# A change to a kernel

A Trainium2 kernel in raw Bass. Each change is traced through the code before it is run; then its result is given, and at the end why.

## The inputs

From the reference program:

~~~python
D_MODEL = 1024
BATCH = 1
SEQ = 256
DEPTH = 2
RMS_EPS = 1e-6
ROPE_THETA = 500000.0
Q_BLOCK = 128
A_HEADS = 8
A_KV_HEADS = 2
A_HEAD_DIM = 64
A_ROT = A_HEAD_DIM // 4
IDX_HEADS = 8
IDX_DIM = 32
IDX_ROT = IDX_DIM // 4
IDX_TOPK_MAX = 256
SC_W = 512
SC_KERNEL = 3
GM_W = 512
GM_GROUPS = 4
GM_GROUP_W = GM_W // GM_GROUPS
GM_CHUNK = 128
M_DINNER = 512
M_HEAD_DIM = 64
M_HEADS = M_DINNER // M_HEAD_DIM
M_GROUPS = 2
M_STATE = 64
M_CONV = 4
M_CHUNK = 128
M_BC = M_GROUPS * M_STATE
M_XBC = M_DINNER + 2 * M_BC
N_BRANCH = 4
BRANCH_W = 512
N_EXPERTS = 16
N_EXPERT_GROUPS = 4
EXPERTS_PER_GROUP = N_EXPERTS // N_EXPERT_GROUPS
TOP_K = 2
D_FF_EXPERT = 512
A_Q = A_HEADS * A_HEAD_DIM
A_KV = A_KV_HEADS * A_HEAD_DIM
IDX_Q = IDX_HEADS * IDX_DIM
IN_SPLITS = (A_Q, A_KV, A_KV, IDX_Q, IDX_DIM, IDX_HEADS,
             SC_W, SC_W, SC_W,
             2 * GM_W,
             M_DINNER, M_XBC, M_HEADS,
             N_BRANCH * D_MODEL)
IN_COLS = sum(IN_SPLITS)
~~~

The reference program's inputs, by name, type and shape:

~~~text
x: float32 [1, 256, 1024]
c: float32 [1, 1024]
positions: int32 [1, 256]
ada_w: float32 [2, 1024, 6144]
ada_b: float32 [2, 6144]
norm1_g: float32 [2, 1024]
w_in: float32 [2, 1024, 9008]
q_norm_g: float32 [2, 64]
k_norm_g: float32 [2, 64]
sc_conv_w: float32 [2, 3, 512]
g_v_norm_g: float32 [2, 512]
g_spatial_w: float32 [2, 4, 128, 128]
g_spatial_b: float32 [2, 4, 128]
m_conv_w: float32 [2, 4, 768]
m_conv_b: float32 [2, 768]
m_dt_bias: float32 [2, 8]
m_a_log: float32 [2, 8]
m_d: float32 [2, 8]
m_norm_g: float32 [2, 512]
w_branch: float32 [2, 4, 512, 1024]
w_out: float32 [2, 1024, 1024]
norm2_g: float32 [2, 1024]
router_w: float32 [1024, 16]
router_bias: float32 [16]
exp_w_gate: float32 [2, 16, 1024, 512]
exp_w_up: float32 [2, 16, 1024, 512]
exp_w_down: float32 [2, 16, 512, 1024]
~~~

## The kernel

This version passes the check below. Parts that the changes do not touch are left out, as marked.

~~~python
import math
from contextlib import ExitStack
import numpy as np
import concourse.bass as bass
from concourse import mybir
F32 = mybir.dt.float32
I32 = mybir.dt.int32
ALU = mybir.AluOpType
ACT = mybir.ActivationFunctionType
AX_X = mybir.AxisListType.X
P = 128
D_MODEL, SEQ, DEPTH = 1024, 256, 2
TT = SEQ // P
KD = D_MODEL // P
W = 512
# ... lines 16 to 21 left out
SC_K, M_K = 3, 4
GG, MH, MP, MG, MN = 4, 8, 64, 2, 64
NE, EG, EPG, FF = 16, 4, 4, 512
CT = W // P
NB = 4
CQ, CK, CV, CQI, CKI, CWI = 0, 512, 640, 768, 1024, 1056
CSB, CSC, CSX, CGU, CGV, CZ, CXBC, CDT, CG = 1064, 1576, 2088, 2600, 3112, 3624, 4136, 4904, 4912
SMALL = AG * AD * 2 + ID + IH + MH
BRANCH_ORDER = (1, 2, 0, 3)
# ... lines 31 to 37 stand in the diff
FILLS = 5 + AROT // 2 + NE + 5
TAKEN = -3e38
RING = 6
UNITS = [(n, h) for n in ("C", "B", "A", "xbc", "gv", "z", "gu", "scc", "scx", "scb") for h in range(2)]
for _i in BRANCH_ORDER:
    for _j in range(2):
        UNITS += [(f"g{_i}{_j}", 0), (f"g{_i}{_j}", 1), (f"b{_i}{_j}", 0)]
# ... lines 45 to 53 left out
PROJ_JOBS = ["C", "B", "A", "xbc", "gv", "z", "gu", "scc", "scx", "scb"]
PROJ_JOBS += [f"g{i}{j}" for i in BRANCH_ORDER for j in range(2)]
S_JOBS = ["h1_0", "h1_1", "qiT", "kiT"]
S_JOBS += [f"dot{t}{g}{u}" for t in range(TT) for g in range(2) for u in range(2)]
# ... lines 58 to 68 stand in the diff
V_JOBS = [PCOL] + V_JOBS
if len(V_JOBS) % 2:
    V_JOBS.remove("pad")
# ... lines 72 to 83 stand in the diff
    shape[axis] = n
    return a.to_broadcast(shape)
def hybrid_trunk(nc, x, c, positions, ada_w, ada_b, norm1_g, w_in, q_norm_g, k_norm_g, sc_conv_w,
                 g_v_norm_g, g_spatial_w, g_spatial_b, m_conv_w, m_conv_b, m_dt_bias, m_a_log, m_d,
                 m_norm_g, w_branch, w_out, norm2_g, router_w, router_bias, exp_w_gate, exp_w_up,
                 exp_w_down, out):
    ctx = ExitStack()
    with ctx:
        def sb(name, shape, dt=F32):
            return ctx.enter_context(nc.sbuf_tensor(name, [P] + shape, dt))
        def sem(name):
            return ctx.enter_context(nc.semaphore(name))
        bank = ctx.enter_context(nc.psum_tensor("bank", [P, 8, W], F32))
        ring = sb("ring", [RING, HK, W])
        ada_buf = sb("ada_buf", [2, 2, W])
# ... lines 99 to 101 left out
        merged = scratch[:, :].rearrange("p (t d) -> p t d", t=TT)
        gate_bc = sb("gate_bc", [2, D_MODEL])
        ada_acc = sb("ada_acc", [2, W])
        ident = sb("ident", [P])
        tri = sb("tri", [P])
        late = sb("late", [P])
        future = sb("future", [SEQ])
# ... lines 109 to 114 stand in the diff
        mrow = sb("mrow", [3, MH])
        gsb = sb("gsb", [GG, P])
        rbias = sb("rbias", [NE])
        rw = sb("rw", [KD, NE])
        wsraw = sb("wsraw", [GG, P])
        wsT = sb("wsT", [GG, P])
# ... lines 121 to 126 left out
        modc = sb("modc", [2, 2, KD])
# ... lines 128 to 142 left out
        P_sb = sb("P_sb", [AH, 3 * P])
        p_flat = P_sb[:, :, :].rearrange("p h s -> p (h s)")
        M_sb = p_flat[:, 0:1024].rearrange("p (h l) -> p h l", h=MH)
# ... lines 146 to 151 stand in the diff
        oT = sb("oT", [NB, CT, SEQ])
        xbc = sb("xbc", [6, SEQ + M_K - 1])
        xbcT = sb("xbcT", [6, SEQ])
# ... lines 155 to 166 left out
        gsig = [qT.rearrange("p i s -> p (i s)").rearrange("p (t n) -> p t n", t=TT), gv[:, :, :]]
# ... lines 168 to 170 left out
        rank = sb("rank", [NE])
        sg = p_flat[:, 0:1024].rearrange("p (m s) -> p m s", m=CT)
        hid = p_flat[:, 1024:2048].rearrange("p (m s) -> p m s", m=CT)
# ... lines 174 to 181 stand in the diff
        v_ready, v_evac = sem("v_ready"), sem("v_evac")
        consts, x_in, pos_in, rw_in = sem("consts"), sem("x_in"), sem("pos_in"), sem("rw_in")
        prow_in, wsraw_in, rows_in, gateb_in = sem("prow_in"), sem("wsraw_in"), sem("rows_in"), sem("gateb_in")
        dve_step, moe_step, CTd_ready = sem("dve_step"), sem("moe_step"), sem("CTd_ready")
        angles_ready, rope_ready = sem("angles_ready"), sem("rope_ready")
        pcol_ready, cact_ready = sem("pcol_ready"), sem("cact_ready")
        ss_ready, mean_ready, rs_ready = sem("ss_ready"), sem("mean_ready"), sem("rs_ready")
        xn_ready, modc_ready = sem("xn_ready"), sem("modc_ready")
        idx_rope, qk_ss, qk_rs, qk_roped = sem("idx_rope"), sem("qk_ss"), sem("qk_rs"), sem("qk_roped")
        dt_abs, dt_exp, dt_log, dt_ready = sem("dt_abs"), sem("dt_exp"), sem("dt_log"), sem("dt_ready")
        relu_used, mask_ready = sem("relu_used"), sem("mask_ready")
        max_ready, exp_ready, p_ready = sem("max_ready"), sem("exp_ready"), sem("p_ready")
        conv_ready, silu_ready = sem("conv_ready"), sem("silu_ready")
        ssd_in, acs_ready, R_ready, dec_exp, diff_ready = (
            sem("ssd_in"), sem("acs_ready"), sem("R_ready"), sem("dec_exp"), sem("diff_ready"))
        decay_in, decay_out, M_ready = sem("decay_in"), sem("decay_out"), sem("M_ready")
        y_ready, y_ss, y_rs, od_ready = sem("y_ready"), sem("y_ss"), sem("y_rs"), sem("od_ready")
# ... lines 199 to 204 stand in the diff
        def ps(name):
            if name in S_JOBS:
                return bank[:, 6 + S_JOBS.index(name) % 2, :]
            return bank[:, 4 + V_JOBS.index(name) % 2, :]
        def pj(name):
            b = 2 * (PROJ_JOBS.index(name) % 2)
            return bank[:, b:b + 2, :]
        block = ctx.enter_context(nc.Block())
        @block.sync
        def _(sp):
# ... lines 215 to 222 left out
            sp.sem_inc(units_read, RING)
            sp.dma_start(x_sb[:, :, :], x[0].rearrange("(t p) d -> p t d", p=P)).then_inc(x_in, 16)
            with sp.Fori(0, DEPTH) as l:
                def load(n, src, dst=None):
                    s = n % RING
                    dst = ring[:, s, :, :] if dst is None else dst
                    sp.dma_start(dst, src).then_inc(slot_loaded[s], 16)
                for n, (name, h) in enumerate(UNITS):
                    s = n % RING
                    ks = slice(HK * h, HK * h + HK)
                    sp.wait_ge(units_read, l * UNITS_L + n + 1)
                    sp.sem_inc(unit_turn, 1)
# ... lines 235 to 254 left out
                def gate_up(n, slot, view, e):
                    for h in range(2):
                        sp.wait_ge(units_read, l * UNITS_L + n + h + 1)
                        load(slot + h, view[e, :, HK * h:HK * h + HK, :])
                def down(n, slot, e):
                    for j in range(2):
                        sp.wait_ge(units_read, l * UNITS_L + n + j + 1)
# ... lines 262 to 265 left out
                with sp.Fori(1, NE) as e:
                    n = MOE0 + 4 + (e - 1) * PER_E
                    this = sp.snap(l * NE + e)
                    last = sp.snap(l * NE + e - 1)
# ... lines 270 to 272 left out
                down(UNITS_L - 2, 4, sp.snap(l * NE + NE - 1))
            sp.wait_ge(layer_done, DEPTH + 1)
            sp.dma_start(out[0].rearrange("(t p) d -> p t d", p=P), x_sb[:, :, :]).then_inc(stored, 16)
# ... lines 276 to 281 stand in the diff
            pool.dma_start(rbias[:, :], router_bias.partition_broadcast(P)).then_inc(rw_in, 16)
            for tile, val in ((ident, 0.0), (tri, 1.0), (late, 0.0), (future, 0.0), (ones, 1.0)):
                pool.memset(tile[:, :], val).then_inc(consts, 1)
# ... lines 285 to 296 left out
            pool.affine_select(out=tri[:, :], in_=tri[:, :], compare_op=ALU.is_ge, fill=0.0,
                               base=0, pattern=[[1, P]], channel_multiplier=-1).then_inc(consts, 1)
            pool.affine_select(out=late[:, :], in_=late[:, :], compare_op=ALU.is_ge, fill=-BIG,
# ... lines 300 to 324 stand in the diff
                for i, src in enumerate((m_dt_bias, m_a_log, m_d)):
                    pool.dma_start(mrow[:, i, :], src[l].partition_broadcast(P)).then_inc(rows_in, 16)
                pool.dma_start(gsb[:, :, :], g_spatial_b[l].partition_broadcast(P)).then_inc(rows_in, 16)
                for i in range(2):
                    c0 = (2 + 3 * i) * D_MODEL
# ... lines 330 to 337 stand in the diff
            pe.sem_inc(proj_evac, 2)
            pe.sem_inc(s_evac, 2)
# ... lines 340 to 345 stand in the diff
                JOBS = {"proj": PROJ_JOBS, "s": S_JOBS, "v": V_JOBS}
                EVAC = {"proj": proj_evac, "s": s_evac, "v": v_evac}
                def begin(kind, name):
                    assert JOBS[kind][done[kind]] == name, (name, JOBS[kind][done[kind]])
                    pe.wait_ge(EVAC[kind], l * NJ[kind] + done[kind] + 1)
                    done[kind] += 1
                    return pj(name) if kind == "proj" else ps(name)
                def loaded():
                    n = done["unit"]
                    done["unit"] += 1
                    pe.wait_ge(slot_loaded[n % RING], l * (16 * SLOT_L[n % RING]) + 16 * LANDED[n])
                    return ring[:, n % RING, :, :]
# ... lines 358 to 370 left out
                def tok_job(name, n=W):
                    b = begin("proj", name)
                    for h in range(2):
                        w = loaded()
                        tok_project([b[:, t, 0:n] for t in range(TT)], w, h, n).then_inc(units_read, 1)
                def chan_job(name):
                    b = begin("proj", name)
                    for h in range(2):
                        w = loaded()
                        chan_project(lambda m: b[:, m // 2, (m % 2) * SEQ:(m % 2) * SEQ + SEQ], w, h, 0,
                                     CT).then_inc(units_read, 1)
                def modulate_transposes(norm):
                    for q in range(4):
                        b = begin("s" if q < 2 else "v", f"h{norm}_{q}")
                        for k in range(2):
                            for t in range(TT):
# ... lines 387 to 410 stand in the diff
                pe.wait_ge(v_evac, l * NVJ + V_JOBS.index("h1_3") + 1 + 2)
                b = begin("proj", "C")
                for h in range(2):
                    w = loaded()
# ... lines 415 to 419 left out
                    chan_project(lambda m: b[:, 1, m * SEQ:m * SEQ + SEQ], w, h, 256, 2).then_inc(units_read, 1)
# ... lines 421 to 434 left out
                pe.wait_ge(s_evac, l * NSJ + S_JOBS.index("kiT") + 1 + 2)
# ... lines 436 to 461 left out
                last.then_inc(v_ready, 1)
# ... lines 463 to 472 left out
                pe.wait_ge(s_evac, l * NSJ + S_JOBS.index("kT") + 1 + 2)
                for t in range(TT):
                    ns = (t + 1) * P
                    for i in range(4):
                        b = begin("v", f"lg{t}{i}")
                        mm(b[:, 0:2 * ns].rearrange("p (h s) -> p h s", h=2), qT[:, i, t * P:t * P + P],
                           kTd[:, :, 0:ns], start=True, stop=True).then_inc(v_ready, 1)
                pe.wait_ge(p_ready, l + 1)
                for i in range(4):
# ... lines 482 to 488 left out
                    pe.wait_ge(s_evac, l * NSJ + S_JOBS.index(f"PT{i}b") + 1 + 2)
# ... lines 490 to 500 left out
                mm(b[:, 16:32], ones[:, :], da, start=True, stop=True).then_inc(v_ready, 1)
                chan_job("scc")
                def cumulative(ch):
                    pe.wait_ge(R_ready, l * 2 + ch + 1)
                    for hh in range(2):
                        b = begin("v", f"ab{ch}{hh}")
                        mm(b[:, :], ones[:, :], scratch[:, ch * 1024 + hh * W:ch * 1024 + hh * W + W],
                           start=True, stop=True).then_inc(v_ready, 1)
                def chunk_output(ch):
# ... lines 510 to 514 left out
                    last.then_inc(v_ready, 1)
# ... lines 516 to 526 left out
                mm(b[:, :], Btok[:, :], xdtd[:, :], start=True, stop=True).then_inc(s_ready, 1)
# ... lines 528 to 530 left out
                pe.wait_ge(s_evac, l * NSJ + S_JOBS.index("states") + 1 + 2)
                mm(b[:, :], xbcT[:, 5, P:2 * P], prevd[:, :], start=True, stop=True).then_inc(v_ready, 1)
                chunk_output(1)
                pe.wait_ge(gv_ready, l + 1)
                for q in range(2):
                    b = begin("v", f"mix{q}")
                    for g in range(2):
                        for ch in range(TT):
                            last = mm(b[:, (g * TT + ch) * P:(g * TT + ch + 1) * P],
# ... lines 540 to 547 stand in the diff
                    elif i == 3:
                        pe.wait_ge(od_ready, l + 1)
                        for q in range(2):
                            b = begin("s", f"odT{q}")
                            for m in range(2):
                                for t in range(TT):
# ... lines 554 to 575 stand in the diff
                    for k in range(2):
                        for t in range(TT):
                            last = tr(b[:, (k * TT + t) * P:(k * TT + t + 1) * P],
                                      merged[:, t, (2 * q + k) * P:(2 * q + k + 1) * P], ident[:, :])
                    last.then_inc(s_ready, 1)
                pe.wait_ge(s_evac, l * NSJ + S_JOBS.index("mT3") + 1 + 2)
                for j in range(2):
                    b2 = [begin("v", f"o{j}{t}") for t in range(TT)]
                    for h in range(2):
                        w = loaded()
                        tok_project([b[:, :] for b in b2], w, h, W).then_inc(units_read, 1)
                pe.wait_ge(xn_ready, l * 2 + 2)
                modulate_transposes(2)
                pe.wait_ge(s_evac, l * NSJ + S_JOBS.index("h2_1") + 1 + 2)
                pe.wait_ge(v_evac, l * NVJ + V_JOBS.index("h2_3") + 1 + 2)
# ... lines 591 to 596 left out
                last.then_inc(v_ready, 1)
                if "pad" in V_JOBS:
                    begin("v", "pad")
                pe.wait_ge(proj_evac, (l + 1) * NPJ + 2)
                pe.wait_ge(s_evac, (l + 1) * NSJ + 2)
                pe.wait_ge(v_evac, (l + 1) * NVJ + 2)
                def gate_up(b0, slot, uses):
                    for h in range(2):
# ... lines 605 to 609 left out
                        last.then_inc(units_read, 1)
                def down(slot, uses, e1):
                    pe.wait_ge(hid_ready, l * NE + e1 + 1)
                    for j in range(2):
# ... lines 614 to 619 left out
                        last.then_inc(units_read, 1)
# ... lines 621 to 627 left out
                    gate_up(2, 2, e + 1)
                pe.wait_ge(down_used, l * NE + NE - 1 + 1)
                down(4, NE, NE)
# ... lines 631 to 636 stand in the diff
            with act.Fori(0, DEPTH) as l:
                seen = {"s": 0, "proj": 0}
                def job(kind, name):
                    jobs = S_JOBS if kind == "s" else PROJ_JOBS
                    assert jobs[seen[kind]] == name, (name, jobs[seen[kind]])
                    seen[kind] += 1
                    if kind == "s":
                        act.wait_ge(s_ready, l * NSJ + seen[kind])
                    else:
                        act.wait_ge(units_read, l * UNITS_L + UNITS.index((name, 1)) + 1 + RING)
# ... lines 647 to 655 stand in the diff
                        last = A(merged[:, t, :], x_sb[:, t, :], ACT.Square, accum_out=st[:, 0, t:t + 1])
                    last.then_inc(ss_ready, 1)
                def modulate(norm):
                    act.wait_ge(modc_ready, l * 2 + norm)
                    for q in range(2):
                        b = job("s", f"h{norm}_{q}")
# ... lines 662 to 665 left out
                        last.then_inc(s_evac, 1)
                sum_squares(1)
                act.wait_ge(mean_ready, l * 2 + 1)
                A(st[:, 2, 0:TT], st[:, 1, 0:TT], ACT.Sqrt).then_inc(rs_ready, 1)
# ... lines 670 to 672 left out
                copy(xbc[:, 4:6, M_K - 1:], b[:, 1, :].rearrange("p (m s) -> p m s", m=2)).then_inc(proj_evac, 1)
# ... lines 674 to 678 left out
                copy(qk[:, :, AH:AH + 2, :], b[:, :, 0:AG * AD].rearrange("p t (g d) -> p t g d", g=AG)
                     ).then_inc(proj_evac, 1)
# ... lines 681 to 684 left out
                last.then_inc(proj_evac, 1)
                act.wait_ge(dt_abs, l + 1)
                A(st[:, 4, 0:16], st[:, 3, 0:16], ACT.Exp, scale=-1.0).then_inc(dt_exp, 1)
                act.wait_ge(dt_exp, l + 1)
                A(st[:, 5, 0:16], st[:, 4, 0:16], ACT.Ln, bias=1.0)
                A(st[:, 7, 0:MH], mrow[:, 1, :], ACT.Exp).then_inc(dt_log, 1)
                act.wait_ge(qk_ss, l + 1)
                A(st[:, 9, 0:20], st[:, 8, 0:20], ACT.Sqrt).then_inc(qk_rs, 1)
                b = job("s", "qiT")
                copy(qiT[:, :, :], b[:, :].rearrange("p (g s) -> p g s", g=2)).then_inc(s_evac, 1)
# ... lines 695 to 697 left out
                last.then_inc(s_evac, 1)
                b = job("proj", "xbc")
                copy(xbc[:, 0:4, M_K - 1:], b[:, :, :].rearrange("p b (m s) -> p (b m) s", m=2)
                     ).then_inc(proj_evac, 1)
                act.wait_ge(qk_roped, l + 1)
                n = 0
                for t in range(TT):
                    ns = (t + 1) * P
                    for g in range(2):
                        for u in range(2):
# ... lines 708 to 710 left out
                            A(scratch[:, (n % 2) * W:(n % 2) * W + 2 * ns], b[:, 0:2 * ns], ACT.Relu
                              ).then_inc(s_evac, 1)
                            n += 1
                for half in range(2):
                    b = job("s", f"qT{half}")
                    copy(qT[:, 2 * half:2 * half + 2, :], b[:, :].rearrange("p (i s) -> p i s", i=2)
                         ).then_inc(s_evac, 1)
# ... lines 718 to 720 left out
                last.then_inc(s_evac, 1)
                b = job("proj", "gv")
                A(gv[:, :, :], b[:, :, :], ACT.Gelu).then_inc(proj_evac, 1)
                act.wait_ge(proj_evac, l * NPJ + PROJ_JOBS.index("gv") + 1 + 2)
# ... lines 725 to 782 left out
                for n, i in enumerate(BRANCH_ORDER):
                    if i == 3:
                        for q in range(2):
# ... lines 786 to 790 left out
                            last.then_inc(s_evac, 1)
                    for j in range(2):
                        b = job("proj", f"g{i}{j}")
                        if 2 * n + j >= 2:
                            act.wait_ge(gsig_used, l * 8 + 2 * n + j - 1)
                        A(gsig[j], b[:, :, :], ACT.Sigmoid).then_inc(proj_evac, 1)
                for q in range(4):
                    b = job("s", f"mT{q}")
                    copy(hT[:, 2 * q:2 * q + 2, :], b[:, :].rearrange("p (k s) -> p k s", k=2)).then_inc(s_evac, 1)
                sum_squares(2)
                act.wait_ge(mean_ready, l * 2 + 2)
                A(st[:, 2, 0:TT], st[:, 1, 0:TT], ACT.Sqrt).then_inc(rs_ready, 1)
                modulate(2)
                act.wait_ge(logit_ready, l + 1)
                A(rt1[:, 0, :, :], rt1[:, 0, :, :], ACT.Sigmoid).then_inc(sig_ready, 1)
                def silu_gate(read, e):
                    act.wait_ge(units_read, l * UNITS_L + MOE0 + read + RING)
                    act.wait_ge(hid_ready, l * NE + e + 1)
                    A(sg.rearrange("p (b m) s -> p b (m s)", b=2), bank[:, 0:2, :], ACT.Silu).then_inc(silu_done, 1)
# ... lines 810 to 813 left out
        def _(dve):
            V = nc.vector
            count = [0]
            def step(ins):
                count[0] += 1
                return ins.then_inc(dve_step, 1)
            def settle():
                dve.wait_ge(dve_step, count[0])
            def arrive():
                count[0] += 1
                dve.sem_inc(dve_step, 1)
            for started in (pcol_ready, layer_done, down_used, acc_ready, hid_ready):
                dve.sem_inc(started, 1)
# ... lines 827 to 846 left out
            for part in (c1, c2, c3):
                step(V.scalar_tensor_tensor(out=ang[:, :, :, :].rearrange("p a t f -> p (a t f)"),
                                            in0=turns[:, :, :, :].rearrange("p a t f -> p (a t f)"), scalar=-part,
                                            in1=ang[:, :, :, :].rearrange("p a t f -> p (a t f)"),
                                            op0=ALU.mult, op1=ALU.add))
                settle()
            step(V.tensor_scalar(ang[:, 1, :, :], ang[:, 1, :, :], math.pi / 2, None, ALU.add))
# ... lines 854 to 859 stand in the diff
            with dve.Fori(0, DEPTH) as l:
                seen = [0]
                def job(name):
                    assert V_JOBS[seen[0]] == name, (name, V_JOBS[seen[0]])
                    seen[0] += 1
# ... lines 865 to 871 stand in the diff
                def evacuated():
# ... lines 873 to 898 stand in the diff
                                    ).then_inc(mean_ready, 1)
                    dve.wait_ge(rs_ready, l * 2 + norm)
                    step(V.reciprocal(st[:, 2, 2:2 + TT], st[:, 2, 0:TT]))
                    settle()
# ... lines 903 to 914 stand in the diff
                    dve.wait_ge(modc_ready, l * 2 + norm)
                def modulate(norm):
                    for q in range(2, 4):
                        b = job(f"h{norm}_{q}")
                        for k in range(2):
                            kk = 2 * q + k
                            last = V.tensor_scalar(hT[:, kk, :], b[:, k * SEQ:k * SEQ + SEQ],
                                                   modc[:, norm - 1, 0, kk:kk + 1], modc[:, norm - 1, 1, kk:kk + 1],
                                                   ALU.mult, ALU.add)
                        last.then_inc(v_evac, 1)
                b = job(PCOL)
# ... lines 926 to 935 stand in the diff
                    x1, x2 = v[:, :, :, 0:half], v[:, :, :, half:2 * half]
                    sin = bcast(rope[:, 0, :, 0:AROT // 2:freq_step], 2, nh)
# ... lines 938 to 951 left out
                dve.wait_ge(proj_evac, l * NPJ + 2 + 2)
# ... lines 953 to 979 left out
                dve.wait_ge(proj_evac, l * NPJ + 3 + 2)
# ... lines 981 to 987 left out
                V.tensor_scalar(st[:, 8, 0:NQ], st[:, 8, 0:NQ], 1.0 / AD, EPS, ALU.mult, ALU.add).then_inc(qk_ss, 1)
# ... lines 989 to 1002 left out
                for t in range(TT):
                    ns = (t + 1) * P
                    for g in range(2):
                        for u in range(2):
                            dve.wait_ge(s_evac, l * NSJ + S_JOBS.index(f"dot{t}{g}{u}") + 1 + 2)
                            for q in range(2):
                                hd = 4 * g + 2 * u + q
                                prev = causal[t] if hd == 0 else spans[t]
                                ins = V.scalar_tensor_tensor(
# ... lines 1012 to 1034 left out
                for k in range(M_K):
                    for m in range(6):
# ... lines 1037 to 1039 left out
                        else:
                            ins = V.scalar_tensor_tensor(out=xbcT[:, m, :], in0=tap, scalar=wk, in1=xbcT[:, m, :],
# ... lines 1042 to 1059 left out
                for t in range(TT):
                    lo, hi = (0, P) if t == 0 else (P, 3 * P)
                    for i in range(4):
# ... lines 1063 to 1065 left out
                        for u in range(2):
                            hd = i + 4 * u
                            ns = hi - lo
                            ins = V.tensor_tensor_reduce(P_sb[:, hd, lo:hi], b[:, u * ns:(u + 1) * ns], masks[t], 1.0,
# ... lines 1070 to 1105 left out
                def decay(ch):
# ... lines 1107 to 1114 left out
                    V.tensor_tensor(M_sb, M_sb, bcast(late[:, :], 1, MH), ALU.add).then_inc(diff_ready, 1)
                def weigh(ch):
                    dve.wait_ge(dec_exp, l * 2 + ch + 1)
                    dve.wait_ge(s_evac, l * NSJ + S_JOBS.index("scT") + 1 + 2)
# ... lines 1119 to 1124 left out
                def skip_y(ch):
                    b = job(f"y{ch}")
                    V.tensor_tensor(y_sb[:, ch, :], y_sb[:, ch, :], b[:, :], ALU.add).then_inc(v_evac, 1)
# ... lines 1128 to 1137 left out
                dve.wait_ge(proj_evac, l * NPJ + PROJ_JOBS.index("scx") + 1 + 2)
# ... lines 1139 to 1153 left out
                V.tensor_tensor(yo.rearrange("p (h q) -> p h q", h=MH), b[:, :].rearrange("p (h q) -> p h q", h=MH),
                                bcast(dtA[:, 3, 1, :], 2, MP), ALU.mult).then_inc(v_evac, 1)
# ... lines 1156 to 1159 left out
                dve.wait_ge(proj_evac, l * NPJ + PROJ_JOBS.index("z") + 1 + 2)
# ... lines 1161 to 1168 left out
                dve.wait_ge(proj_evac, l * NPJ + PROJ_JOBS.index("scb") + 1 + 2)
                V.tensor_tensor(oT[:, 1, :, :], oT[:, 1, :, :], scb, ALU.mult).then_inc(ob_ready, 1)
# ... lines 1171 to 1176 left out
                dve.wait_ge(proj_evac, l * NPJ + PROJ_JOBS.index("gu") + 1 + 2)
                for q in range(2):
                    b = job(f"mix{q}")
                    for g in range(2):
                        m = 2 * q + g
                        last = V.scalar_tensor_tensor(
                            out=oT[:, 2, m, :].rearrange("p (c t) -> p c t", c=TT),
                            in0=b[:, g * SEQ:g * SEQ + SEQ].rearrange("p (c t) -> p c t", c=TT),
                            scalar=col("gvg", m), in1=bcast(gsb[:, m, :], 1, TT), op0=ALU.mult, op1=ALU.add)
# ... lines 1186 to 1230 stand in the diff
                        V.tensor_tensor(merged[:, t, j * W:j * W + W], b[:, :], gate_bc[:, 0, j * W:j * W + W],
                                        ALU.mult).then_inc(v_evac, 1)
                evacuated()
                V.tensor_tensor(x_sb[:, :, :], x_sb[:, :, :], merged, ALU.add).then_inc(x_mid, 1)
# ... lines 1235 to 1242 left out
                V.tensor_copy(R(0), b[:, 0:TT * NE].rearrange("p (t e) -> p t e", t=TT)).then_inc(v_evac, 1)
                if "pad" in V_JOBS:
                    seen[0] += 1
                    dve.wait_ge(v_evac, l * NVJ + NVJ - 1 + 2)
                    dve.sem_inc(v_evac, 1)
                evacuated()
                dve.sem_inc(logit_ready, 1)
# ... lines 1250 to 1351 left out
~~~

## The check

Each version is built for the chip and then run in the instruction-level simulator with its race detector on. The run must end, and the outputs must be finite and agree with the reference within bounds. A version can fail by a data race, a semaphore race, a deadlock, NaN or inf, wrong values, a read of memory that it has not written, or a refusal by the build. The simulator fills memory that was never written with NaN and refuses most reads of bytes that still belong to an earlier tile.

## Change 1, to the kernel above

~~~diff
--- before.py
+++ after.py
@@ -31,7 +31,7 @@
 PR = {}
 PROWS = 0
 for _name, _n in (("norm1", KD), ("norm2", KD), ("adab", 6 * KD), ("scw", SC_K * CT), ("gvg", CT),
-                  ("mcw", M_K * 6), ("mcb", 6), ("mng", CT), ("c", KD)):
+                  ("mcw", M_K * 6), ("mcb", 6), ("mng", CT)):
     PR[_name] = PROWS
     PROWS += _n
 BIG = 1e30
@@ -58,11 +58,15 @@
 S_JOBS += ["qT0", "qT1", "kT", "xs0", "xs1", "Bt"]
 S_JOBS += [x for i in range(4) for x in (f"PT{i}a", f"PT{i}b", f"PV{i}")]
 S_JOBS += ["scT", "states", "odT0", "odT1", "mT0", "mT1", "mT2", "mT3", "h2_0", "h2_1"]
-V_JOBS = ["modA", "h1_2", "h1_3", "wsT"]
+V_JOBS = ["h1_2", "h1_3", "wsT"]
 V_JOBS += [f"lg{t}{i}" for t in range(TT) for i in range(4)]
 V_JOBS += ["acs", "ab00", "ab01", "y0", "ab10", "ab11", "yoff", "y1", "mix0", "mix1"]
-V_JOBS += [f"b{i}{j}{t}" for i in BRANCH_ORDER for j in range(2) for t in range(TT)]
-V_JOBS += ["gate10", "gate11", "modB", "gate20", "gate21"]
+CHUNKS = [4, 5, 6, 7, 8, 9, 10, 11, 0, 1, 2, 3]
+GATE_STEPS = [(i, j) for i in BRANCH_ORDER for j in range(2)]
+V_JOBS_OF_STEP = {1: ["gate10", "gate11"], 2: ["mod67"], 3: ["mod89"], 4: ["gate20", "gate21"], 5: ["mod01"],
+                  6: ["mod23"]}
+for _n, (_i, _j) in enumerate(GATE_STEPS):
+    V_JOBS += [f"b{_i}{_j}{t}" for t in range(TT)] + V_JOBS_OF_STEP.get(_n, [])
 V_JOBS += [f"o{j}{t}" for j in range(2) for t in range(TT)]
 V_JOBS += ["h2_2", "h2_3", "router", "pad"]
 PCOL = "pcol"
@@ -72,12 +76,12 @@
 assert len(PROJ_JOBS) % 2 == 0 and len(S_JOBS) % 2 == 0 and len(V_JOBS) % 2 == 0
 BY_UNIT = {f"b{i}{j}1": UNITS.index((f"b{i}{j}", 0)) for i in BRANCH_ORDER for j in range(2)}
 BY_UNIT |= {f"o{j}{t}": UNITS.index((f"o{j}", 1)) for j in range(2) for t in range(TT)}
-BY_CHUNK = {"modA": 3, "gate10": 4, "gate11": 5, "modB": 9, "gate20": 10, "gate21": 11}
+BY_CHUNK = {"gate10": 0, "gate11": 1, "mod67": 3, "mod89": 5, "gate20": 6, "gate21": 7, "mod01": 9, "mod23": 11}
 V_PLAIN = [n for n in V_JOBS if n not in BY_UNIT and n not in BY_CHUNK and n != "pad"]
 NVR = len(V_PLAIN)
 NPJ, NSJ, NVJ = len(PROJ_JOBS), len(S_JOBS), len(V_JOBS)
 MOD_CHUNKS = 6 * D_MODEL // W
-ADA_U = MOD_CHUNKS * 4
+ADA_0 = 4
 def bcast(ap, axis, n):
     a = ap.unsqueeze(axis)
     shape = list(a.shape)
@@ -109,6 +113,8 @@
         ones = sb("ones", [P])
         invf = sb("invf", [AROT // 2])
         prow = sb("prow", [P])
+        c_raw = sb("c_raw", [KD])
+        mod_sum = sb("mod_sum", [2, 2 * KD])
         pcol = sb("pcol", [P])
         cact = sb("cact", [KD])
         gain = sb("gain", [2, AD])
@@ -146,6 +152,8 @@
         y_sb = p_flat[:, 1024:2048].rearrange("p (t d) -> p t d", t=TT)
         xdt = p_flat[:, 2048:3072].rearrange("p (t d) -> p t d", t=TT)
         PT = sb("PT", [AH * 3 * P + 8])
+        ada_place = [ada_buf[:, 0, :, :], ada_buf[:, 1, :, :]] + [
+            PT[:, i * 2 * W:(i + 1) * 2 * W].rearrange("p (k n) -> p k n", k=2) for i in range(2)]
         scc = PT[:, 0:CT * SEQ].rearrange("p (m s) -> p m s", m=CT)
         cx = PT[:, CT * SEQ:CT * SEQ + CT * (SEQ + 2)].rearrange("p (m s) -> p m s", m=CT)
         scb = PT[:, CT * (2 * SEQ + 2):CT * (3 * SEQ + 2)].rearrange("p (m s) -> p m s", m=CT)
@@ -174,8 +182,9 @@
         slot_loaded = [sem(f"slot_loaded{s}") for s in range(RING)]
         units_read = sem("units_read")
         unit_turn = sem("unit_turn")
-        ada_loaded = [sem(f"ada_loaded{s}") for s in range(2)]
+        ada_loaded = [sem(f"ada_loaded{s}") for s in range(4)]
         ada_freed = sem("ada_freed")
+        c_in = sem("c_in")
         acc_ready, acc_used = sem("acc_ready"), sem("acc_used")
         proj_evac = sem("proj_evac")
         s_ready, s_evac = sem("s_ready"), sem("s_evac")
@@ -199,6 +208,7 @@
         gv_ss, gv_mean, gv_rs, gv_ready = sem("gv_ss"), sem("gv_mean"), sem("gv_rs"), sem("gv_ready")
         oc_ready, ob_ready, gsig_used, merged_ready = (
             sem("oc_ready"), sem("ob_ready"), sem("gsig_used"), sem("merged_ready"))
+        mod0_read = sem("mod0_read")
         x_mid, logit_ready, sig_ready, comb_ready = sem("x_mid"), sem("logit_ready"), sem("sig_ready"), sem("comb_ready")
         silu_done, hid_ready, down_used = sem("silu_done"), sem("hid_ready"), sem("down_used")
         layer_done, stored = sem("layer_done"), sem("stored")
@@ -276,6 +286,16 @@
             sp.wait_ge(stored, 16)
         @block.gpsimd
         def _(pool):
+            pool.dma_start(c_raw[:, :], c[0].rearrange("(k p) -> p k", p=P),
+                           allow_slow_non_contiguous=True).then_inc(c_in, 16)
+            ada_v = ada_w.rearrange("l (k p) n -> l p k n", p=P)
+            pool.sem_inc(ada_freed, 4)
+            def ada(layer, chunk, at):
+                for q in range(4):
+                    pool.wait_ge(ada_freed, 4 * at + q + 1)
+                    pool.dma_start(ada_place[q], ada_v[layer, :, 2 * q:2 * q + 2, chunk * W:chunk * W + W]
+                                   ).then_inc(ada_loaded[q], 16)
+            ada(0, 0, 0)
             pool.dma_start(pos_i[:, :], positions[0].rearrange("(t p) -> p t", p=P),
                            allow_slow_non_contiguous=True).then_inc(pos_in, 16)
             pool.dma_start(rw[:, :, :], router_w.rearrange("(k p) e -> p k e", p=P)).then_inc(rw_in, 16)
@@ -300,25 +320,17 @@
                                base=0, pattern=[[1, P]], channel_multiplier=-1).then_inc(consts, 1)
             pool.affine_select(out=future[:, :], in_=future[:, :], compare_op=ALU.is_ge, fill=-BIG,
                                base=P, pattern=[[-1, SEQ]], channel_multiplier=1).then_inc(consts, 1)
-            pool.sem_inc(ada_freed, 2)
-            ada_v = ada_w.rearrange("l (k p) n -> l p k n", p=P)
+            for n in range(1, ADA_0):
+                ada(0, n, n)
             with pool.Fori(0, DEPTH) as l:
                 pool.wait_ge(pcol_ready, l + 1)
                 rows = (("norm1", norm1_g[l]), ("norm2", norm2_g[l]), ("adab", ada_b[l]),
                         ("scw", sc_conv_w[l].rearrange("k n -> (k n)")), ("gvg", g_v_norm_g[l]),
                         ("mcw", m_conv_w[l].rearrange("k n -> (k n)")), ("mcb", m_conv_b[l]),
-                        ("mng", m_norm_g[l]), ("c", c[0]))
+                        ("mng", m_norm_g[l]))
                 for name, src in rows:
                     v = src.rearrange("(r j) -> r j", j=P)
                     pool.dma_start(prow[PR[name]:PR[name] + v.shape[0], :], v).then_inc(prow_in, 16)
-                def ada(u):
-                    chunk, q = u // 4, u % 4
-                    pool.wait_ge(ada_freed, l * ADA_U + u + 1)
-                    pool.dma_start(ada_buf[:, u % 2, :, :],
-                                   ada_v[l, :, 2 * q:2 * q + 2, chunk * W:chunk * W + W]
-                                   ).then_inc(ada_loaded[u % 2], 16)
-                for u in range(4):
-                    ada(u)
                 pool.wait_ge(layer_done, l + 1)
                 pool.dma_start(gain[:, 0, :], q_norm_g[l].partition_broadcast(P)).then_inc(rows_in, 16)
                 pool.dma_start(gain[:, 1, :], k_norm_g[l].partition_broadcast(P)).then_inc(rows_in, 16)
@@ -330,8 +342,10 @@
                     pool.dma_start(gate_bc[:, i, :], ada_b[l, c0:c0 + D_MODEL].partition_broadcast(P)
                                    ).then_inc(gateb_in, 16)
                 pool.dma_start(wsraw[:, :, :], g_spatial_w[l].rearrange("g t s -> t g s")).then_inc(wsraw_in, 16)
-                for u in range(4, ADA_U):
-                    ada(u)
+                next_l = pool.snap((l + 1) % DEPTH)
+                pool.wait_ge(ob_ready, l + 1)
+                for n, chunk in enumerate(CHUNKS):
+                    ada(l if n < 8 else next_l, chunk, ADA_0 + l * MOD_CHUNKS + n)
         @block.tensor
         def _(pe):
             mm, tr = nc.tensor.matmul, nc.tensor.transpose
@@ -340,6 +354,15 @@
             pe.sem_inc(v_evac, 2)
             pe.sem_inc(acc_used, 2)
             pe.wait_ge(consts, FILLS + 4)
+            def chunk_columns(b, i, at):
+                for q in range(4):
+                    last = mm(b[:, 4 * i + q:4 * i + q + 1], ada_acc[:, at, q * P:q * P + P], ones[:, 0:1],
+                              start=True, stop=True)
+                last.then_inc(acc_used, 1)
+            for n in range(ADA_0):
+                pe.wait_ge(acc_ready, n + 2)
+                chunk_columns(bank[:, 4, :], n, n % 2)
+            pe.wait_ge(mod0_read, 1)
             with pe.Fori(0, DEPTH) as l:
                 done = {"proj": 0, "s": 0, "v": 0, "unit": 0}
                 NJ = {"proj": NPJ, "s": NSJ, "v": NVJ}
@@ -387,24 +410,19 @@
                                 last = tr(b[:, (k * TT + t) * P:(k * TT + t + 1) * P],
                                           merged[:, t, (2 * q + k) * P:(2 * q + k + 1) * P], ident[:, :])
                         last.then_inc(s_ready if q < 2 else v_ready, 1)
-                def mod_columns(name, chunks, l_chunk0):
+                def mod_columns(name, n):
                     b = begin("v", name)
-                    for i in range(chunks):
-                        n = l_chunk0 + i
-                        pe.wait_ge(acc_ready, l * MOD_CHUNKS + n + 2)
-                        for q in range(4):
-                            last = mm(b[:, 4 * i + q:4 * i + q + 1], ada_acc[:, n % 2, q * P:q * P + P],
-                                      ones[:, 0:1], start=True, stop=True)
-                        last.then_inc(acc_used, 1)
+                    for i in range(2):
+                        pe.wait_ge(acc_ready, ADA_0 + l * MOD_CHUNKS + n + i + 2)
+                        chunk_columns(b, i, (n + i) % 2)
                 def mod_row(name, n):
                     b = begin("v", name)
-                    pe.wait_ge(acc_ready, l * MOD_CHUNKS + n + 2)
+                    pe.wait_ge(acc_ready, ADA_0 + l * MOD_CHUNKS + n + 2)
                     mm(b[:, :], ones[:, :], ada_acc[:, n % 2, :], start=True, stop=True).then_inc(acc_used, 1)
                 pe.wait_ge(down_used, l * NE + 1)
                 b = begin("v", PCOL)
-                pe.wait_ge(prow_in, (l + 1) * (9 * 16))
+                pe.wait_ge(prow_in, (l + 1) * (8 * 16))
                 tr(b[:, 0:PROWS], prow[0:PROWS, :], ident[0:PROWS, 0:PROWS]).then_inc(v_ready, 1)
-                mod_columns("modA", 4, 0)
                 pe.wait_ge(xn_ready, l * 2 + 1)
                 modulate_transposes(1)
                 pe.wait_ge(s_evac, l * NSJ + S_JOBS.index("h1_1") + 1 + 2)
@@ -540,8 +558,10 @@
                                       gv[:, ch, (2 * q + g) * P:(2 * q + g + 1) * P], wsT[:, 2 * q + g, :],
                                       start=True, stop=True)
                     last.then_inc(v_ready, 1)
-                for i in BRANCH_ORDER:
-                    if i == 1:
+                for n, (i, j) in enumerate(GATE_STEPS):
+                    if j == 1:
+                        pass
+                    elif i == 1:
                         pe.wait_ge(ob_ready, l + 1)
                     elif i == 2:
                         pe.wait_ge(oc_ready, l + 1)
@@ -554,22 +574,19 @@
                                     last = tr(b[:, (m * TT + t) * P:(m * TT + t + 1) * P],
                                               y_sb[:, t, (2 * q + m) * P:(2 * q + m + 1) * P], ident[:, :])
                             last.then_inc(s_ready, 1)
-                    for j in range(2):
-                        tok_job(f"g{i}{j}")
-                        w = loaded()
-                        if i == 3 and j == 0:
-                            pe.wait_ge(s_evac, l * NSJ + S_JOBS.index("odT1") + 1 + 2)
-                        for t in range(TT):
-                            b = begin("v", f"b{i}{j}{t}")
-                            for k in range(CT):
-                                last = mm(b[:, :], oT[:, i, k, t * P:t * P + P], w[:, k, :],
-                                          start=(k == 0), stop=(k == CT - 1))
-                            last.then_inc(units_read if t else v_ready, 1)
-                mod_row("gate10", 4)
-                mod_row("gate11", 5)
-                mod_columns("modB", 4, 6)
-                mod_row("gate20", 10)
-                mod_row("gate21", 11)
+                    tok_job(f"g{i}{j}")
+                    w = loaded()
+                    if i == 3 and j == 0:
+                        pe.wait_ge(s_evac, l * NSJ + S_JOBS.index("odT1") + 1 + 2)
+                    for t in range(TT):
+                        b = begin("v", f"b{i}{j}{t}")
+                        for k in range(CT):
+                            last = mm(b[:, :], oT[:, i, k, t * P:t * P + P], w[:, k, :],
+                                      start=(k == 0), stop=(k == CT - 1))
+                        last.then_inc(units_read if t else v_ready, 1)
+                    for name in V_JOBS_OF_STEP.get(n, []):
+                        (mod_row if name[0] == "g" else mod_columns)(
+                            name, BY_CHUNK[name] - (name[0] == "m"))
                 pe.wait_ge(merged_ready, l + 1)
                 for q in range(4):
                     b = begin("s", f"mT{q}")
@@ -631,6 +648,8 @@
         @block.scalar
         def _(act):
             A = nc.scalar.activation
+            act.wait_ge(c_in, 16)
+            A(cact[:, :], c_raw[:, :], ACT.Silu).then_inc(cact_ready, 1)
             act.wait_ge(angles_ready, 1)
             A(rope[:, :, :, :], ang[:, :, :, :], ACT.Sin).then_inc(rope_ready, 1)
             act.wait_ge(x_in, 16)
@@ -647,9 +666,6 @@
                     return ps(name) if kind == "s" else pj(name)
                 def copy(dst, src):
                     return A(dst, src, ACT.Copy)
-                act.wait_ge(pcol_ready, l + 2)
-                act.wait_ge(acc_ready, l * MOD_CHUNKS + 1)
-                A(cact[:, :], pcol[:, PR["c"]:PR["c"] + KD], ACT.Silu).then_inc(cact_ready, 1)
                 def sum_squares(norm):
                     act.wait_ge(layer_done if norm == 1 else x_mid, l + 1)
                     for t in range(TT):
@@ -854,6 +870,31 @@
             settle()
             V.tensor_scalar(ang[:, :, :, :], ang[:, :, :, :], 3.1415925, -3.1415925, ALU.min, ALU.max
                             ).then_inc(angles_ready, 1)
+            def ada_chunk(n, at):
+                dve.wait_ge(acc_used, at + 1)
+                acc = ada_acc[:, n % 2, :]
+                for q in range(4):
+                    dve.wait_ge(ada_loaded[q], (at + 1) * 16)
+                    for k in range(2):
+                        w, ck = ada_place[q][:, k, :], cact[:, 2 * q + k:2 * q + k + 1]
+                        if q == 0 and k == 0:
+                            ins = V.tensor_scalar(acc, w, ck, None, ALU.mult)
+                        else:
+                            ins = V.scalar_tensor_tensor(out=acc, in0=w, scalar=ck, in1=acc, op0=ALU.mult,
+                                                         op1=ALU.add)
+                        if k == 1:
+                            ins.then_inc(ada_freed, 1)
+                            dve.wait_ge(ada_freed, 4 * at + q + 1 + 4)
+                        else:
+                            step(ins)
+                            settle()
+                dve.sem_inc(acc_ready, 1)
+            dve.wait_ge(cact_ready, 1)
+            for n in range(ADA_0):
+                ada_chunk(n, n)
+            dve.wait_ge(acc_used, ADA_0 + 2)
+            V.tensor_copy(mod_sum[:, 0, :], bank[:, 4, 0:2 * KD]).then_inc(mod0_read, 1)
+            dve.wait_ge(mod0_read, 1)
             dve.wait_ge(rope_ready, 1)
             dve.sem_clear(dve_step)
             count[0] = 0
@@ -865,7 +906,7 @@
                     if name in BY_UNIT:
                         dve.wait_ge(units_read, l * UNITS_L + BY_UNIT[name] + 1 + RING)
                     elif name in BY_CHUNK:
-                        dve.wait_ge(acc_used, l * MOD_CHUNKS + BY_CHUNK[name] + 1 + 2)
+                        dve.wait_ge(acc_used, ADA_0 + l * MOD_CHUNKS + BY_CHUNK[name] + 1 + 2)
                     else:
                         dve.wait_ge(v_ready, l * NVR + V_PLAIN.index(name) + 1)
                     return ps(name)
@@ -873,26 +914,6 @@
                     dve.wait_ge(v_evac, l * NVJ + seen[0] + 2)
                 def col(name, i=0, n=1):
                     return pcol[:, PR[name] + i:PR[name] + i + n]
-                def ada_chunk(n):
-                    dve.wait_ge(acc_used, l * MOD_CHUNKS + n + 1)
-                    for q in range(4):
-                        u = 4 * n + q
-                        dve.wait_ge(ada_loaded[u % 2], l * (ADA_U // 2 * 16) + (u // 2 + 1) * 16)
-                        for k in range(2):
-                            w, ck = ada_buf[:, u % 2, k, :], cact[:, 2 * q + k:2 * q + k + 1]
-                            acc = ada_acc[:, n % 2, :]
-                            if q == 0 and k == 0:
-                                ins = V.tensor_scalar(acc, w, ck, None, ALU.mult)
-                            else:
-                                ins = V.scalar_tensor_tensor(out=acc, in0=w, scalar=ck, in1=acc, op0=ALU.mult,
-                                                             op1=ALU.add)
-                            if k == 1:
-                                ins.then_inc(ada_freed, 1)
-                                dve.wait_ge(ada_freed, l * ADA_U + u + 1 + 2)
-                            else:
-                                step(ins)
-                                settle()
-                    dve.sem_inc(acc_ready, 1)
                 def norm_scale(norm):
                     dve.wait_ge(ss_ready, l * 2 + norm)
                     V.tensor_scalar(st[:, 1, 0:TT], st[:, 0, 0:TT], 1.0 / D_MODEL, EPS, ALU.mult, ALU.add
@@ -903,12 +924,13 @@
                     for t in range(TT):
                         last = V.tensor_scalar(merged[:, t, :], x_sb[:, t, :], st[:, 2, 2 + t:3 + t], None, ALU.mult)
                     last.then_inc(xn_ready, 1)
-                def mod_cols(norm, b):
+                def mod_cols(norm):
                     a0 = (0 if norm == 1 else 3) * KD
-                    step(V.tensor_tensor(modc[:, norm - 1, 1, :], b[:, 0:KD], col("adab", a0, KD), ALU.add))
-                    V.tensor_tensor(modc[:, norm - 1, 0, :], b[:, KD:2 * KD], col("adab", a0 + KD, KD), ALU.add
-                                    ).then_inc(v_evac, 1)
-                    evacuated()
+                    step(V.tensor_tensor(modc[:, norm - 1, 1, :], mod_sum[:, norm - 1, 0:KD], col("adab", a0, KD),
+                                         ALU.add))
+                    step(V.tensor_tensor(modc[:, norm - 1, 0, :], mod_sum[:, norm - 1, KD:], col("adab", a0 + KD, KD),
+                                         ALU.add))
+                    settle()
                     V.scalar_tensor_tensor(out=modc[:, norm - 1, 0, :], in0=modc[:, norm - 1, 0, :], scalar=1.0,
                                            in1=col(f"norm{norm}", 0, KD), op0=ALU.add, op1=ALU.mult
                                            ).then_inc(modc_ready, 1)
@@ -926,10 +948,7 @@
                 V.tensor_copy(pcol[:, 0:PROWS], b[:, 0:PROWS]).then_inc(v_evac, 1)
                 evacuated()
                 dve.sem_inc(pcol_ready, 1)
-                dve.wait_ge(cact_ready, l + 1)
-                for n in range(4):
-                    ada_chunk(n)
-                mod_cols(1, job("modA"))
+                mod_cols(1)
                 norm_scale(1)
                 modulate(1)
                 def rotate(v, nh, half, freq_step, done):
@@ -1186,45 +1205,43 @@
                     last.then_inc(v_evac, 1)
                 evacuated()
                 V.tensor_tensor(oT[:, 2, :, :], oT[:, 2, :, :], uT[:, :, :], ALU.mult).then_inc(oc_ready, 1)
-                for n, i in enumerate(BRANCH_ORDER):
-                    for j in range(2):
-                        dve.wait_ge(proj_evac, l * NPJ + PROJ_JOBS.index(f"g{i}{j}") + 1 + 2)
-                        for t in range(TT):
-                            b = job(f"b{i}{j}{t}")
-                            part = merged[:, t, j * W:j * W + W]
-                            if n == 0:
-                                V.tensor_tensor(part, gsig[j][:, t, :], b[:, :], ALU.mult).then_inc(v_evac, 1)
-                            else:
-                                V.tensor_tensor(gsig[j][:, t, :], gsig[j][:, t, :], b[:, :], ALU.mult
-                                                ).then_inc(v_evac, 1)
-                        evacuated()
-                        if n == 0:
-                            dve.sem_inc(gsig_used, 1)
-                            continue
+                dve.wait_ge(gateb_in, (l + 1) * 32)
+                def take_sums(name):
+                    b = job(name)
+                    if name[0] == "g":
+                        i, j = int(name[4]) - 1, int(name[5])
+                        V.tensor_tensor(gate_bc[:, i, j * W:j * W + W], gate_bc[:, i, j * W:j * W + W], b[:, :],
+                                        ALU.add).then_inc(v_evac, 1)
+                    else:
+                        norm, part = {"mod01": (0, 0), "mod23": (0, 1), "mod67": (1, 0), "mod89": (1, 1)}[name]
+                        V.tensor_copy(mod_sum[:, norm, part * KD:part * KD + KD], b[:, 0:KD]).then_inc(v_evac, 1)
+                for n, (i, j) in enumerate(GATE_STEPS):
+                    dve.wait_ge(proj_evac, l * NPJ + PROJ_JOBS.index(f"g{i}{j}") + 1 + 2)
+                    for t in range(TT):
+                        b = job(f"b{i}{j}{t}")
+                        part = merged[:, t, j * W:j * W + W]
+                        dst = part if n < 2 else gsig[j][:, t, :]
+                        V.tensor_tensor(dst, gsig[j][:, t, :], b[:, :], ALU.mult).then_inc(v_evac, 1)
+                    evacuated()
+                    if n < 2:
+                        dve.sem_inc(gsig_used, 1)
+                    else:
                         for t in range(TT):
                             part = merged[:, t, j * W:j * W + W]
                             last = V.tensor_tensor(part, part, gsig[j][:, t, :], ALU.add)
                             if t == 0:
                                 step(last)
                         last.then_inc(gsig_used, 1)
-                        dve.wait_ge(gsig_used, l * 8 + 2 * n + j + 1)
-                dve.sem_inc(merged_ready, 1)
-                dve.wait_ge(gateb_in, (l + 1) * 32)
-                def gate_row(i, j):
-                    b = job(f"gate{i + 1}{j}")
-                    V.tensor_tensor(gate_bc[:, i, j * W:j * W + W], gate_bc[:, i, j * W:j * W + W], b[:, :], ALU.add
-                                    ).then_inc(v_evac, 1)
-                ada_chunk(4)
-                ada_chunk(5)
-                gate_row(0, 0)
-                gate_row(0, 1)
-                for n in range(6, 10):
-                    ada_chunk(n)
-                mod_cols(2, job("modB"))
-                ada_chunk(10)
-                ada_chunk(11)
-                gate_row(1, 0)
-                gate_row(1, 1)
+                        dve.wait_ge(gsig_used, l * 8 + n + 1)
+                    if n == len(GATE_STEPS) - 1:
+                        dve.sem_inc(merged_ready, 1)
+                    for name in V_JOBS_OF_STEP.get(n, []):
+                        take_sums(name)
+                    if n < len(CHUNKS) // 2:
+                        for m in (2 * n, 2 * n + 1):
+                            ada_chunk(m, ADA_0 + l * MOD_CHUNKS + m)
+                evacuated()
+                mod_cols(2)
                 for j in range(2):
                     for t in range(TT):
                         b = job(f"o{j}{t}")
~~~

### Trace

1. Diff, in order.
- The `c` rows leave `prow`. Names left: norm1, norm2, adab, scw, gvg, mcw, mcb, mng.
- V_JOBS drops `modA`/`modB` and weaves gate and mod jobs between branch steps. BY_CHUNK is renumbered, and ADA_0 = 4 replaces ADA_U.
- New SBUF: `c_raw` (32 B) and `mod_sum` (128 B) per partition. `ada_place` adds two views of `PT`.
- New semaphores: two more `ada_loaded`, `c_in`, `mod0_read`.
- Pool: `c_raw` load, chunks 0 to 3 before the loop, twelve per layer after `ob_ready`.
- PE: prologue columns in bank 4, mod and gate jobs inside the steps.
- ACT: Silu of c once; the per-layer waits on `pcol_ready` and `acc_ready` go.
- DVE: `ada_chunk` hoisted, `mod_sum`, `take_sums`, new step loop.

2. Rows and job counts. Eight names give eight DMAs, and PE waits `(l + 1) * (8 * 16)`. PROWS = 8+8+48+12+4+24+6+4 = 114, below 128. V_JOBS: 1 pcol, 3, 8 lg, 10, 16 b, 8 gate/mod, 4 o, 4 with pad = 54. That is even, so `pad` stays and the assert holds.

3. Buffer rotation. Pool adds 4 to `ada_freed`; the load for (at, q) waits `4 * at + q + 1`. At 0: 1..4, met by the start value. At 1, q=0 needs 5, which is chunk 0's q=0 release. At 4: 17..20, against 4+16 = 20 after the prologue. At 27, q=3: 112 = 4 + 108, the release of at 26. DVE waits `ada_loaded[q]` at `(at + 1) * 16`. Only one DMA per q is in flight, because the next waits for DVE's release of that same q. No other DMA can fill the count.

4. `ada_acc`. acc_used starts at 2, acc_ready at 1. Chunk at=0 waits 1, at=1 waits 2, at=2 waits 3 (chunk 0 read). PE waits `n + 2`; DVE has made acc_ready at+2 by a `sem_inc` placed after waiting `ada_freed` at 4*at+3+5, which includes the last operation's own completion increment. In the loop at = 4 + 12l + n; 4 and 12 are even, so `n % 2` keeps the alternation.

5. Prologue PSUM. Is bank 4 read while PE writes it? DVE waits `acc_used` ≥ ADA_0 + 2 = 6 = 2 + 4 chunks, then copies 16 columns. PE waits `mod0_read` before the loop, where pcol takes bank 4. Closed. Each `start=True` clears written-bits but not data, per the Trainium skill's PSUM page, so earlier columns survive, and none of them is accumulated later.

6. Could the prologue deadlock? Pool queues chunk 0, positions and constants before `for n in range(1, ADA_0)`. ACT needs only `c_in` for cact. DVE finishes the angles, waits cact_ready, then consumes chunk 0 and frees it for pool. PE adds acc_used before its consts wait, and that wait needs pool work queued before chunk 1. No cycle.

7. Steps. CHUNKS gives n=0,1 → 4,5; 2..5 → 6..9; 6,7 → 10,11; 8..11 → 0..3. Step 0 computes n=0,1; step 1 runs gate10 (0) and gate11 (1), then n=2,3. Step 2 runs mod67 (PE start 3-1=2), then n=4,5. Step 3: mod89, then 6,7. Step 4: gate20 and gate21, then 8,9. Step 5: mod01, then 10,11. Step 6: mod23. Every job finds its chunks one step back, and every chunk finds its acc slot released by the job just taken. DVE's wait for gate10 in layer 0 is 4+0+3 = 7, and acc_used after at=4 is 2+5 = 7.

8. PE and DVE queue order match: b0, b1, then V_JOBS_OF_STEP[n]. ACT's sigmoid at step s needs gsig_used s-1, raised by DVE in step s-2 before its chunks. That count is 1, 2 for steps 0, 1 and n+1 later, so ACT does not depend on a later chunk. `merged_ready` rises at n=7 after waiting gsig_used 8l+8.

9. `PT` as a load target. Places 2 and 3 cover floats 0..1023 and 1024..2047; PT has 3080. They overlap `scc` (0..1023) and `cx` (1024..2055). Can a load land while these are live? Pool waits `ob_ready` ≥ l+1, raised by the product with `scb`. The convolution that reads cx precedes this multiplication into the same `oT[:, 1]`, after DVE has waited for scc, scx and scb projections. Attention reads of PT by PE precede ACT's scc evacuation. The exact convolution waits are in left-out lines.

10. The reverse direction: ACT writes PT again in layer l+1, after PE passed `p_ready` from DVE, which follows all DVE reads of chunk n=11. Prologue reads precede layer 0's `p_ready` too. The cx pads lie where attention's PT was already rewritten each layer, so they cannot depend on a one-time fill. Other aliases declared in left-out lines cannot be examined.

11. Values. Prologue columns 0..7 are chunks 0,1 (shift), 8..15 chunks 2,3 (scale). `mod_sum[:, 0, 0:KD]` adds adab 0, the second half adab KD. Chunks 6..9 feed norm 2 with a0 = 3*KD. Gates 4,5 and 10,11 match offsets 2 and 5 times D_MODEL. Chunks 0..3 in layer l use `next_l`, while the bias comes from the next layer's pcol. In the last layer next_l = 0, an unused but legal load. `c_raw` as `(k p) -> p k` equals the transposed rows; c does not vary by layer.

12. Does `mod_cols` read settled data? mod_cols(2) follows `evacuated()`; mod_cols(1) follows mod0_read in layer 0 and pcol's evacuated() count in layer 1. Its two sums are stepped and settled before the in-place scale.

13. Removed ACT waits. sum_squares(1) writes `merged` after `layer_done`; PE's last reads of merged were h2 transposes, evacuated by ACT itself and by DVE before layer_done. In layer 0 ACT already follows angles_ready and x_in, and the hoisted DVE chunks never touch scratch. cact is written once.

14. Bank shift: h1_2 now uses bank 5 instead of 4. PE waited `down_used` ≥ l*NE + 1, covering the previous layer's MoE reads, before pcol. `gateb_in` is awaited before the step loop; its DMAs are queued ahead of pool's ob_ready wait. `dve_step` is cleared after the last prologue settle, on the same engine.

15. Operands: `ada_place` views start at partition 0 with dim 0 the partitions, float32 throughout; growth is 160 B. The modulo under `snap` is the only builder form not otherwise printed.

16. Nothing found fails. The riskiest new access is the DMA into PT over scc and cx, closed by `pool.wait_ge(ob_ready, l + 1)`. The remaining doubt lies in unprinted aliases. The forecast is a pass.

Verdict before the run: it passes the check (chance of passing: 84 in 100).

### Result

The version passed the check.

## Why change 1 passed

A near version deadlocked:

~~~text
DeadlockException: Deadlock detected!
simulate(): machine quiescent with 9 timeline(s) still parked — deadlock:
  Core 0: DVE waits for PE, PE waits for PL, PL waits for DVE.
  The program has branches, so an instruction said to be still to come may never run.
  Core 0: DVE is stuck at I-3310 (TensorCopy, kernel.py:948): v_ready (Sem119) is 0 and must be >= 1. PE I-1292 (Matmult, kernel.py:425) would add 1, but PE is stuck at it; 32 more instructions would add to it.
[cut]
~~~

From that version to this one:

~~~diff
--- before.py
+++ after.py
@@ -422,5 +422,5 @@
                 pe.wait_ge(down_used, l * NE + 1)
                 b = begin("v", PCOL)
-                pe.wait_ge(prow_in, (l + 1) * (9 * 16))
+                pe.wait_ge(prow_in, (l + 1) * (8 * 16))
                 tr(b[:, 0:PROWS], prow[0:PROWS, :], ident[0:PROWS, 0:PROWS]).then_inc(v_ready, 1)
                 pe.wait_ge(xn_ready, l * 2 + 1)
~~~

The easiest place to break was the row count. The kernel code now names eight entries in `rows`, each loaded by one DMA with `.then_inc(prow_in, 16)`, so a layer adds 8 × 16 = 128. PE waits for `(l + 1) * (8 * 16)`: 128, then 256, exactly what has been added.

The near version kept `(9 * 16)`, so in layer 0 PE needed 144 and `prow_in` stopped at 128. The transpose of `prow` behind that wait never ran, so `v_ready` stayed 0. DVE's first job in the layer, the `TensorCopy` of pcol, needs `v_ready` ≥ 1. The message says so: DVE waits for PE's Matmult, and PE waits for PL. The last link, PL on DVE, is likely `pool.wait_ge(ob_ready, l + 1)`. More row DMAs come only in the next layer, behind it and behind `pcol_ready`, which DVE raises after that copy.

The rule, from the code and the message: a wait that needs the data of all the DMAs issued by then on one semaphore, each with `.then_inc` of 16, must equal 16 times their number. A larger number is met only if more DMAs follow, and here those wait behind the stuck DVE. A smaller one could pass early, because the Trainium skill's DMA page says only the full count means that the data has landed (not run).

The trace in hindsight. Step 2 decided it: eight row DMAs against `(l + 1) * (8 * 16)`, which the near run confirms as the line that mattered. One clause of step 7 is too wide: step 0 takes no gate or mod job, so the slots of its chunks n=0,1 were released by the prologue's column jobs in layer 0 and by `mod23` of the previous layer in layer 1. The waits still hold. Steps 9, 10 and 13 rested partly on left-out lines: the convolution waits, the fill of the `cx` pads and unseen aliases. Step 15 left the modulo under `snap` open. The pass settles in the simulator that the build accepts it, and that the loads into `PT` caused no reported race or wrong value. It settles nothing about the chip.

To carry over. When a change removes a DMA from a list whose completions share one semaphore, each adding 16, recount the list and compare 16 times its length with every wait on that semaphore, per loop trip.
